# A change to a kernel

A Trainium2 kernel in Tile for eight cores. Each change is traced through the code before it is run; then its result is given, and at the end why.

## The inputs

From the reference program:

~~~python
D_MODEL = 2048
BATCH = 1
SEQ = 256
DEPTH = 1
MIX_WIDTH = D_MODEL
GDN_WIDTH = MIX_WIDTH // 2
POOL_WIDTH = MIX_WIDTH - GDN_WIDTH
GDN_HEAD_DIM = 128
GDN_HEADS = GDN_WIDTH // GDN_HEAD_DIM
CONV_K = 4
CHUNK = 64
POOL_WINDOWS = (2, 4, 8, 16)
POOL_GROUPS = len(POOL_WINDOWS)
POOL_GROUP_DIM = POOL_WIDTH // POOL_GROUPS
MEM_LEN = 256
XATTN_HEADS = 4
XATTN_HEAD_DIM = D_MODEL // XATTN_HEADS
D_FF = 4 * D_MODEL
IN_COLS = 4 * GDN_WIDTH + 2 * GDN_HEADS + POOL_WIDTH
DEEPNORM_ALPHA = (2.0 * DEPTH) ** 0.25
DEEPNORM_BETA = (8.0 * DEPTH) ** -0.25
LN_EPS = 1e-5
NORM_EPS = 1e-6
kernel_name = "hybrid_gdn_pool_deepnorm_layer"
~~~

The reference program's inputs, by name, type and shape, before any split over the cores:

~~~text
x: bfloat16 [1, 256, 2048]
mem: bfloat16 [1, 256, 2048]
w_in: bfloat16 [1, 2048, 5136]
conv_w: bfloat16 [1, 4, 3072]
a_log: bfloat16 [1, 8]
dt_bias: bfloat16 [1, 8]
gdn_norm_w: bfloat16 [1, 128]
pool_w: bfloat16 [1, 4, 256, 256]
pool_scale: bfloat16 [1, 1024]
w_out: bfloat16 [1, 2048, 2048]
ln1_g: bfloat16 [1, 2048]
ln1_b: bfloat16 [1, 2048]
xq_w: bfloat16 [1, 2048, 2048]
xk_w: bfloat16 [1, 2048, 2048]
xv_w: bfloat16 [1, 2048, 2048]
xo_w: bfloat16 [1, 2048, 2048]
ln2_g: bfloat16 [1, 2048]
ln2_b: bfloat16 [1, 2048]
w_up: bfloat16 [1, 2048, 8192]
w_down: bfloat16 [1, 8192, 2048]
ln3_g: bfloat16 [1, 2048]
ln3_b: bfloat16 [1, 2048]
~~~

## The kernel

This version passes the check below. Parts that the changes do not touch are left out, as marked.

~~~python
import math
import numpy as np
import ml_dtypes
import concourse.bass as bass
from concourse import mybir
BF = mybir.dt.bfloat16
F32 = mybir.dt.float32
ACT = mybir.ActivationFunctionType
ALU = mybir.AluOpType
AX = mybir.AxisListType
ALPHA = 2.0 ** 0.25
LN_EPS = 1e-5
# ... lines 13 to 32 left out
def _pack(parts, dt):
    offs, cols, o = {}, [], 0
# ... lines 35 to 40 left out
def _tables():
# ... lines 42 to 64 left out
    sc = np.zeros((128, 2))
    sc[0:16:2, 0] = 1.0 / 2048
    sc[1:16:2, 1] = 1.0 / 2048
    fp["selc"] = sc
    tf, foffs = _pack(fp, np.float32)
    core = np.zeros((8, 128, 10), np.float32)
    band = np.zeros((8, 256, 256), np.float32)
    t = np.arange(256)
    for k in range(8):
        core[k, :, k] = 1.0
        core[k, :, 8 + k % 2] = 1.0
        win = 2 << (k // 2)
        m = (t[:, None] <= t[None, :]) & (t[:, None] > t[None, :] - win)
        band[k] = m / np.minimum(t[None, :] + 1, win) - np.eye(256)
    return tb, offs, tf, foffs, core, band.astype(ml_dtypes.bfloat16), np.eye(128).astype(ml_dtypes.bfloat16)
def kernel(tc, ins, outs):
# ... lines 81 to 84 left out
    tf_d = nc.inline_tensor(tf, name="tbl_f")
    core_d = nc.inline_tensor(core_np, name="tbl_core")
    band_d = nc.inline_tensor(band_np, name="tbl_band")
    pid = nc.sync.partition_id()
    pair = nc.s_assert_within(pid >> 1, 0, 3)
    V, S, G, T = nc.vector, nc.scalar, nc.gpsimd, nc.tensor
    dma, gdma = nc.sync.dma_start, nc.gpsimd.dma_start
    ET = mybir.EngineType
    def copyS(out, in_, scale=1.0):
        return S.activation(out, in_, ACT.Identity, scale=scale)
    def copyV(out, in_):
        return V.tensor_copy(out, in_)
    def mm(out, lhsT, rhs, start=True, stop=True):
# ... lines 98 to 108 stand in the diff
                q[0] -= 1
            n -= 1
    def drain():
        while units or posts:
            fill(1)
    def job(fns, post, lag=4):
# ... lines 115 to 121 stand in the diff
            tc.manual_schedule(engines={ET.PE, ET.Activation, ET.DVE, ET.Pool, ET.SP}):
        def bankF(nm):
            return psF.tile([128, 512], F32, name=nm, tag="F")
        def bankC(nm):
            return psC.tile([128, 512], F32, name=nm, tag="C")
        def bankT(nm):
            return psT.tile([128, 1024], BF, name=nm, tag="T")
        identt = per.tile([128, 128], BF, name="identt")
        tbl = per.tile([128, tb.shape[1]], BF, name="tbl")
        tfl = per.tile([128, tf.shape[1]], F32, name="tfl")
        cor = per.tile([128, 10], F32, name="cor")
        ident = identt[:]
        def cb(k, p=128):
            o, n = offs[k]
            return tbl[0:p, o:o + n]
        def cf(k, p=128):
            o, n = foffs[k]
            return tfl[0:p, o:o + n]
        def bc(ap, n):
            return ap.unsqueeze(1).to_broadcast([128, n, 128])
        epc = per.tile([128, 4], F32, name="epc")
        S.preload_act_table_set("natural_log_exp_and_others")
        for n, e in enumerate((NORM_EPS, NORM_EPS, LN_EPS, 1.0)):
            V.memset(epc[:, n:n + 1], e)
        E_L2, E_RMS, E_LN, E_ONE = range(4)
        def powr(out, in_, eps, p):
            S.activation(out, in_, ACT.Ln, bias=epc[:, eps:eps + 1])
            S.activation(out, out, ACT.Exp, scale=p)
        wout = per.tile([128, 16, 256], BF, name="wout", tag="w3")
        xo = per.tile([128, 16, 256], BF, name="xo", tag="w2")
        wq = [per.tile([128, 16, 256], BF, name=f"wq{a}", tag=f"w{a}") for a in range(2)]
        Ka = per.tile([128, 8, 2, 256], BF, name="Ka")
        Va = per.tile([128, 8, 2, 256], BF, name="Va")
        U = per.tile([128, 8, 256], BF, name="U")
        Mg = per.tile([128, 8, 256], BF, name="Mg")
        Mp = per.tile([128, 8, 256], BF, name="Mp")
        H1 = per.tile([128, 16, 130], BF, name="H1")
        S1 = per.tile([16, 256], F32, name="S1")
        S2 = per.tile([16, 256], F32, name="S2")
        PT = per.tile([128, 8, 2, 128], BF, name="PT")
        H2 = per.tile([128, 16, 258], BF, name="H2")
        res = per.tile([128, 512], BF, name="res")
        rcv = [per.tile([128, 512], BF, name=f"rcv{j}") for j in range(8)]
        FG = [per.tile([128, 8, 256], BF, name=f"FG{j}") for j in range(2)]
        cols = per.tile([128, 128], F32, name="cols")
        xown = per.tile([128, 2, 256], BF, name="xown")
        Kh = per.tile([128, 4, 256], BF, name="Kh")
        lnr = per.tile([8, 4, 256], BF, name="lnr")
        shared = [Ka, Va, Mg, Mp, H1, S1, S2, PT, H2, res] + rcv + FG
        cctx = tc.collective(replica_groups=GROUPS, shared_outs=[t[:] for t in shared], sems=len(shared))
        with cctx as cc:
            sem_of = {id(t): cc.sems[n] for n, t in enumerate(shared)}
            def bcast(dst, src, tile_, **pat):
                s = sem_of[id(tile_)]
                inc = cc.remote_dma_broadcast_einops(dst, src, remote_sem=s, **pat)
                cc.wait_inc(s, inc, acquire=[dst])
            early = tc.sbuf_pool(name="early", bufs=1)
            ep = early.__enter__()
            wkt = {n: ep.tile([128, 16, 128], BF, name="w_" + n) for n in "kvqz"}
            wp = ep.tile([128, 16, 256], BF, name="wp")
# ... lines 182 to 188 stand in the diff
            pw = ep.tile([128, 2, 128], BF, name="pw")
            win = ins["w_in"][0]
            def wcols(start, n):
# ... lines 192 to 223 stand in the diff
                for j in range(8):
# ... lines 225 to 255 stand in the diff
            bas = ep.tile([128, 4], F32, name="bas")
            V.reduce_sum(bas[:], ba[:], AX.X)
            sc1f = ep.tile([128, 2], F32, name="sc1f")
            copyS(sc1f[:], sc1[:])
            bav = bas[:].rearrange("p (h c) -> p c h", c=2)
            sp = ep.tile([128, 2], F32, name="sp")
            spu = ep.tile([128, 6], F32, name="spu")
            V.tensor_scalar(spu[:, 0:2], bav[:, 1, :], sc1f[:, 1:2], None, ALU.add)
            V.tensor_scalar(spu[:, 2:4], spu[:, 0:2], -1.0, None, ALU.mult)
            V.tensor_tensor(spu[:, 2:4], spu[:, 0:2], spu[:, 2:4], ALU.min)
            ea = ep.tile([128, 1], F32, name="ea")
# ... lines 267 to 272 stand in the diff
            V.tensor_scalar(beta[:], beta[:], 1.0, None, ALU.add)
            V.reciprocal(beta[:], beta[:])
            V.tensor_scalar(nbeta[:], beta[:], -1.0, None, ALU.mult)
            V.scalar_tensor_tensor(sp[:], spu[:, 0:2], 0.0, spu[:, 4:6], ALU.max, ALU.add)
            graw = ep.tile([128, 2], F32, name="graw")
            V.tensor_scalar(graw[:], sp[:], ea[:], -1.0, ALU.mult, ALU.mult)
# ... lines 279 to 285 stand in the diff
                V.tensor_scalar(dB[:, h, :], ident, nbeta[:, h:h + 1], None, ALU.mult)
            eg = ep.tile([128, 4], F32, name="eg")
            S.activation(eg[:, 0:2], graw[:], ACT.Exp)
            V.tensor_tensor(eg[:, 2:4], eg[:, 0:2], nbeta[:], ALU.mult)
            MC = ep.tile([128, 2, 128], BF, name="MC")
            gB = ep.tile([128, 2, 128], BF, name="gB")
# ... lines 292 to 351 stand in the diff
            mm(p2[:, 0:128], gB[:, 1, :], cb("tri"), False, True)
            for e, (m, c) in enumerate((("low", 0), ("tri", 1))):
                mm(p2[:, 128 + e:129 + e], cb(m), ghl[:, c:c + 1], True, False)
                mm(p2[:, 128 + e:129 + e], cb(m), ghl[:, 2 + c:3 + c], False, True)
            MB = ep.tile([128, 2, 128], BF, name="MB")
            bes = ep.tile([128, 1], F32, name="bes")
# ... lines 358 to 394 stand in the diff
                state["ssq"] = norm("q", bankF)
            vb = ep.tile([128, 2, 128], BF, name="vb")
            def vtr():
                t = bankT("tr")
                for h in range(2):
                    T.transpose(t[:, h * 128:(h + 1) * 128], yy["v"][:, h * 128:(h + 1) * 128], ident)
                state["vt"] = t
            def vbs():
                for h in range(2):
                    V.tensor_scalar(vb[:, h, :], state["vt"][:, h * 128:(h + 1) * 128], beta[:, h:h + 1], None, ALU.mult)
            kdec = ep.tile([128, 128], BF, name="kdec")
            kbe = ep.tile([128, 128], BF, name="kbe")
            def ktr():
                t = bankT("tr")
                for h in range(2):
                    T.transpose(t[:, h * 128:(h + 1) * 128], kn[:, h * 128:(h + 1) * 128], ident)
                state["kt"] = t
            def kds():
                V.tensor_scalar(kdec[:], state["kt"][:, 0:128], ex2[:, 128:129], None, ALU.mult)
                V.tensor_scalar(kbe[:], state["kt"][:, 128:256], bes[:], None, ALU.mult)
            aT = ep.tile([128, 2, 128], BF, name="aT")
            qe = ep.tile([128, 128], BF, name="qe")
            def aqm():
                aq = bankF("aqp")
                for h in range(2):
                    hs = slice(h * 128, (h + 1) * 128)
                    mm(aq[:, hs], kn[:, hs], state["qn"][:, hs])
                state["aq"] = aq
            def aqs():
                V.scalar_tensor_tensor(aT[:], state["aq"][:, 0:256].rearrange("p (a b) -> p a b", a=2), sc, MB[:], ALU.mult, ALU.mult)
# ... lines 425 to 432 stand in the diff
            def ppm(h, kt):
                if kt == 0:
                    state["pp", h] = bankF("pp")
                mm(state["pp", h][:, 0:256], xT[:, kt, h * 128:(h + 1) * 128], wp[:, kt, :], kt == 0, kt == 15)
            def bandm(ct, h):
                if ct == 0 and h == 0:
                    state["pq"] = bankF("pq")
                mm(state["pq"][:, ct * 256:(ct + 1) * 256], pt_[:, h, ct * 128:(ct + 1) * 128], band[:, h, :], h == 0, h == 1)
            def pwm(ct):
                if ct == 0:
                    state["pm"] = bankF("pm")
                mm(state["pm"][:, 0:256], pw[:, ct, :], pld[:, ct, :], ct == 0, ct == 1)
            def pmpost():
                S.activation(mx[:], state["pm"][:, 0:256], ACT.Identity, scale=col(13))
                bcast(Mp[:], mx[:], Mp, repeat="R p f -> S p R f")
            def mtr(b, h, j):
                if j == 0:
                    state["mt"] = bankT("tr")
                for e in range(2):
                    kt = b * 8 + j + e
                    T.transpose(state["mt"][:, (j + e) * 128:(j + e + 1) * 128], mb[:, h, kt * 128:(kt + 1) * 128], ident)
            def mtpost(b, h):
                t = state["mt"]
                return lambda: evac(1, memT[:, b * 8:(b + 1) * 8, h * 128:(h + 1) * 128], t[:].rearrange("p (j c) -> p j c", j=8))
            kvs = ep.tile([128, 2, 2, 256], BF, name="kvs")
# ... lines 458 to 480 stand in the diff
                    evac(1, memT[:, b * 8:(b + 1) * 8, h * 128:(h + 1) * 128], state["mtb"].pop(0)[:].rearrange("p (j c) -> p j c", j=8))
                last = us[-1]
                def l2():
# ... lines 484 to 498 stand in the diff
            FILL = 5
            for s in lv:
                nxt = ep.tile([128, 2, 2, 128], BF, name="XX", tag="XX", bufs=2)
                ypt = ep.tile([128, 2, 128], BF, name="Yt", tag="Yt", bufs=2)
                for h in range(2):
                    yp = bankC("yp")
                    mm(yp[:, 0:128], ident, ident, True, False)
                    mm(yp[:, 0:128], AT[s][:, h, :], cur[h][:, 0, :], False, True)
                    cp(h, ypt[:, h, :], yp[:, 0:128])
                fill(FILL)
                for h in range(2):
                    xp = bankC("xp")
# ... lines 511 to 517 left out
                fill(FILL)
                cur = [nxt[:, 0], nxt[:, 1]]
            while "qn" not in state or "aq" not in state:
                fill(1)
            fill(5)
            uw = bankC("uw")
# ... lines 524 to 527 left out
            copyV(u1[:], uw[:, 0:128])
            copyS(nw2[:], uw[:, 128:256], scale=-1.0)
            fill(5)
            s1p = bankC("s1p")
            mm(s1p[:, 0:128], kdec[:], u1[:])
            s1 = ep.tile([128, 128], BF, name="s1")
            copyV(s1[:], s1p[:, 0:128])
            vnp = bankC("vnp")
            op = bankC("op")
            mm(vnp[:, 0:128], cur[1][:, 1, :], vb[:, 1, :], True, False)
            fill(5)
            mm(vnp[:, 0:128], nw2[:], s1[:], False, True)
            vn = ep.tile([128, 128], BF, name="vn")
            copyV(vn[:], vnp[:, 0:128])
            mm(op[:, 0:128], u1[:], aT[:, 0, :])
            mm(op[:, 128:256], s1[:], qe[:], True, False)
            fill(5)
            mm(op[:, 128:256], vn[:], aT[:, 1, :], False, True)
            osq = ep.tile([128, 256], BF, name="osq")
            S.activation(osq[:], op[:, 0:256], ACT.Square)
            ozz = ep.tile([128, 256], BF, name="ozz")
            V.tensor_tensor(ozz[:], op[:, 0:256], zz[:], ALU.mult)
            fill(5)
            msp = bankC("msp")
            mm(msp[:, 0:256], cb("mean128"), osq[:])
            rms = ep.tile([128, 256], F32, name="rms", tag="rs")
            powr(rms[:], msp[:, 0:256], E_RMS, -0.5)
            og = ep.tile([128, 256], BF, name="og")
# ... lines 556 to 582 stand in the diff
                for r in range(8):
                    mm(ph[i][:, 0:256], wout[:, r, i * 128:(i + 1) * 128], Mg[:, r, :], False, r == 7)
                V.scalar_tensor_tensor(h1p[:, i, :], xown[:, i, :], ALPHA, ph[i][:, 0:256], ALU.mult, ALU.add)
                S.activation(sq1[:, i, :], h1p[:, i, :], ACT.Square)
                V.tensor_scalar(src1[:, 0:2, i, 0:128], h1p[:, i, :].rearrange("p (t c) -> p t c", t=2), col(16 + i), None, ALU.mult)
            s1v = src1[:, :, :, 0:128]
            copyV(s1v[:, 2:4], s1v[:, 0:2])
            G.tensor_copy(s1v[:, 4:6], s1v[:, 0:2])
# ... lines 591 to 611 stand in the diff
            V.scalar_tensor_tensor(s1o[:], S1[:, 128:256], cor[0:16, 9:10], s1o[:], ALU.mult, ALU.add)
            pcs = bankC("pcs")
            mm(pcs[:, 0:128], cf("selm", 16), s1o[:])
            mm(pcs[:, 128:256], cf("selv", 16), s1o[:])
            mm(pcs[:, 256:258], s1o[:], cf("selc", 16))
            nmo = lp.tile([128, 128], F32, name="nmo")
            sdo = lp.tile([128, 128], F32, name="sdo")
            mv = lp.tile([128, 8], F32, name="mv")
# ... lines 620 to 622 left out
            powr(sdo[:], sdo[:], E_LN, 0.5)
            copyV(mv[:, 0:2], pcs[:, 256:258])
            V.tensor_tensor(mv[:, 2:3], mv[:, 0:1], mv[:, 0:1], ALU.mult)
            V.tensor_tensor(mv[:, 3:4], mv[:, 1:2], mv[:, 2:3], ALU.subtract)
            powr(mv[:, 5:6], mv[:, 3:4], E_LN, -0.5)
            V.tensor_scalar(mv[:, 5:6], mv[:, 5:6], 512.0 ** -0.5, None, ALU.mult)
            qT = lp.tile([128, 4, 128], BF, name="qT")
            for hc in range(4):
                pq_ = (bankF if hc % 2 else bankC)("pq")
                for kt in range(16):
                    mm(pq_[:, 0:130], wq[hc // 2][:, kt, (hc % 2) * 128:(hc % 2 + 1) * 128], H1[:, kt, :], kt == 0, kt == 15)
                gq = lp.tile([128, 2], F32, name="gq", tag="gq", bufs=2)
                qa = lp.tile([128, 128], F32, name="qa", tag="qa", bufs=2)
                copyS(gq[:], pq_[:, 128:130])
                V.scalar_tensor_tensor(qa[:], sdo[:], gq[:, 1:2], pq_[:, 0:128], ALU.mult, ALU.add)
                V.scalar_tensor_tensor(qT[:, hc, :], nmo[:], gq[:, 0:1], qa[:], ALU.mult, ALU.add)
            pS = bankC("pS")
            for hc in range(4):
                mm(pS[:, 0:256], qT[:, hc, :], Kh[:, hc, :], hc == 0, hc == 3)
            smx = lp.tile([128, 4], F32, name="smx")
            V.reduce_max(smx[:, 0:1], pS[:, 0:256], AX.X)
            V.tensor_scalar(smx[:, 1:2], smx[:, 0:1], mv[:, 5:6], -1.0, ALU.mult, ALU.mult)
            Pe = lp.tile([128, 256], F32, name="Pe")
            S.activation(Pe[:], pS[:, 0:256], ACT.Exp, bias=smx[:, 1:2], scale=mv[:, 5:6], accum_out=smx[:, 2:3])
            V.reciprocal(smx[:, 3:4], smx[:, 2:3])
            Pn = lp.tile([128, 256], BF, name="Pn")
            V.tensor_scalar(Pn[:], Pe[:], smx[:, 3:4], None, ALU.mult)
            t = bankT("tr")
            for m in range(2):
                T.transpose(t[:, m * 128:(m + 1) * 128], Pn[:, m * 128:(m + 1) * 128], ident)
# ... lines 653 to 658 stand in the diff
                    for ht in range(4):
                        mm(pu[:, mt * 256:(mt + 1) * 256], Va[:, 2 * hm + ht // 2, ht % 2, mt * 128:(mt + 1) * 128],
                           xo[:, 4 * hm + ht, :], ht == 0, ht == 3)
                evac(hm, U[:, 2 * hm:2 * hm + 2, :].rearrange("p a b -> p (a b)"), pu[:])
            def bstats(stt, nm):
                pb = bankC("pb")
                mm(pb[:, 0:256], cf("selm", 16), stt[:])
                mm(pb[:, 256:512], cf("selv", 16), stt[:])
                m = lp.tile([128, 256], F32, name=nm + "m")
                v = lp.tile([128, 256], F32, name=nm + "v")
                copyV(m[:], pb[:, 0:256])
                V.tensor_tensor(v[:], m[:], m[:], ALU.mult)
                V.scalar_tensor_tensor(v[:], v[:], -1.0, pb[:, 256:512], ALU.mult, ALU.add)
                return m, v
            m1, v1 = bstats(S1, "b1")
            r1 = lp.tile([128, 256], F32, name="r1")
            powr(r1[:], v1[:], E_LN, -0.5)
            ah1 = lp.tile([128, 2, 256], F32, name="ah1")
            agb = lp.tile([128, 4], F32, name="agb")
            V.tensor_scalar(agb[:], cols[:, 16:20], ALPHA, None, ALU.mult)
            for i in range(2):
                E = V if i == 0 else G
                E.tensor_tensor(ah1[:, i, :], h1p[:, i, :], m1[:], ALU.subtract)
                E.tensor_tensor(ah1[:, i, :], ah1[:, i, :], r1[:], ALU.mult)
                E.tensor_scalar(ah1[:, i, :], ah1[:, i, :], agb[:, i:i + 1], agb[:, 2 + i:3 + i], ALU.mult, ALU.add)
            for n in range(4):
                pl = bankF("pl")
                mm(pl[:, 0:256], cb("spread", 8), lnr[:, n, :])
                evac(n, lnb[:, n, :], pl[:, 0:256])
            h2p = lp.tile([128, 2, 256], BF, name="h2p")
            sq2 = lp.tile([128, 2, 256], BF, name="sq2")
            src2 = lp.tile([128, 2, 258], BF, name="src2")
            copyV(src2[:, :, 256:258], cols[:, 20:24].rearrange("p (g i) -> p i g", g=2))
            for i in range(2):
                px = bankC("px")
                n = 0
                for hm in range(4):
                    for mt in range(2):
                        mm(px[:, 0:256], U[:, 2 * hm + mt, i * 128:(i + 1) * 128], PT[:, 2 * hm:2 * hm + 2, mt, :], n == 0, n == 7)
                        n += 1
                V.tensor_tensor(h2p[:, i, :], px[:, 0:256], ah1[:, i, :], ALU.add)
                V.tensor_scalar(src2[:, i, 0:256], h2p[:, i, :], col(20 + i), None, ALU.mult)
                S.activation(sq2[:, i, :], h2p[:, i, :], ACT.Square)
            bcast(H2[:].rearrange("p (r i) c -> p r (i c)", r=8), src2[:].rearrange("p i c -> p (i c)"), H2, repeat="R p f -> S p R f")
            stats(h2p, sq2, S2, "st2")
            t = bankT("tr")
            for th in range(2):
                for i in range(2):
                    T.transpose(t[:, th * 256 + i * 128:th * 256 + (i + 1) * 128], h2p[:, i, th * 128:(th + 1) * 128], ident)
            srcr = lp.tile([128, 512], BF, name="srcr")
            copyS(srcr[:], t[:, 0:512])
            bcast(res[:], srcr[:], res, rearrange="R (S p) f -> S (R p) f")
            m2, v2 = bstats(S2, "b2")
            nm2 = lp.tile([128, 256], F32, name="nm2")
# ... lines 713 to 718 stand in the diff
                pu = (bankF if f % 2 else bankC)("pup")
                for kt in range(16):
                    mm(pu[:, 0:258], wup[f // 2][:, kt, (f % 2) * 128:(f % 2 + 1) * 128], H2[:, kt, :], kt == 0, kt == 15)
                gw = lp.tile([128, 2], F32, name="gw", tag="gw", bufs=3)
                copyS(gw[:], pu[:, 256:258])
                ta = lp.tile([128, 256], F32, name="ta", tag="ta", bufs=3)
                V.scalar_tensor_tensor(ta[:], sd2[:], gw[:, 1:2], pu[:, 0:256], ALU.mult, ALU.add)
                V.scalar_tensor_tensor(ta[:], nm2[:], gw[:, 0:1], ta[:], ALU.mult, ALU.add)
                V.scalar_tensor_tensor(ff[:, f, :], ta[:], 0.0, ta[:], ALU.max, ALU.mult)
            resf = lp.tile([128, 2, 2], F32, name="resf")
            jk = lp.tile([128, 256], F32, name="jk", tag="jk", bufs=2)
            for th in range(2):
                rv = res[:, th * 256:(th + 1) * 256]
                V.reduce_sum(resf[:, th, 0:1], rv, AX.X)
                S.activation(jk[:], rv, ACT.Square, accum_out=resf[:, th, 1:2])
            pr = bankC("pr")
            mm(pr[:, 0:4], cf("rowm"), resf[:].rearrange("p a b -> p (a b)"))
            rm = lp.tile([128, 2, 2], F32, name="rm")
            copyV(rm[:].rearrange("p a b -> p (a b)"), pr[:, 0:4])
            rr = lp.tile([128, 2, 4], F32, name="rr")
            r2 = []
            for th in range(2):
                V.tensor_tensor(rr[:, th, 0:1], rm[:, th, 0:1], rm[:, th, 0:1], ALU.mult)
                V.tensor_tensor(rr[:, th, 1:2], rm[:, th, 1:2], rr[:, th, 0:1], ALU.subtract)
                powr(rr[:, th, 2:3], rr[:, th, 1:2], E_LN, -0.5)
                powr(rr[:, th, 3:4], rr[:, th, 1:2], E_LN, -1.0)
                r = lp.tile([128, 256], F32, name=f"r2_{th}")
                V.tensor_scalar(r[:], res[:, th * 256:(th + 1) * 256], rm[:, th, 0:1], rr[:, th, 2:3], ALU.subtract, ALU.mult)
                G.tensor_tensor(r[:], r[:], lnb[:, 0, :], ALU.mult)
                G.tensor_tensor(r[:], r[:], lnb[:, 1, :], ALU.add)
# ... lines 749 to 759 left out
            for th in range(2):
# ... lines 761 to 779 left out
                fin = lp.tile([128, 256], BF, name=f"fin{th}")
# ... lines 781 to 786 left out
~~~

## The check

Each version is built for the chip and then run in the instruction-level simulator with its race detector on. The run must end, and the outputs must be finite and agree with the reference within bounds. A version can fail by a data race, a semaphore race, a deadlock, NaN or inf, wrong values, a read of memory that it has not written, or a refusal by the build. The simulator fills memory that was never written with NaN and refuses most reads of bytes that still belong to an earlier tile. Tile gives a tile its slot at its first write; tiles of one tag take their slots in the order in which the code first writes them, while other ready work may be reordered; a deadlock over slots is found when the kernel is built.

## Change 1, to the kernel above

~~~diff
--- before.py
+++ after.py
@@ -98,11 +98,15 @@
         return T.matmul(out, lhsT, rhs, start=start, stop=stop)
     def evac(n, out, in_):
         (copyS if n % 2 else copyV)(out, in_)
+    def gate(ap):
+        G.memset(ap, 0.0)
     units, posts = [], []
     def fill(n):
         while n > 0 and (units or posts):
-            if posts and (posts[0][0] <= 0 or not units):
-                posts.pop(0)[1]()
+            due = [q for q in posts if q[0] <= 0 or not units]
+            if due:
+                posts.remove(due[0])
+                due[0][1]()
                 continue
             units.pop(0)()
             for q in posts:
@@ -115,7 +119,8 @@
         last = fns[-1]
         def tail():
             last()
-            posts.append([lag, post])
+            for n, p in enumerate(post if isinstance(post, list) else [post]):
+                posts.append([lag + 3 * n, p])
         units.extend(fns[:-1] + [tail])
     with tc.sbuf_pool(name="per", bufs=1) as per, tc.psum_pool(name="psF", bufs=2) as psF, \
             tc.psum_pool(name="psT", bufs=2) as psT, tc.psum_pool(name="psC", bufs=4) as psC, \
@@ -182,7 +187,8 @@
             xT = ep.tile([128, 16, 256], BF, name="xT")
             xb = ep.tile([128, 2, 2048], BF, name="xb", tag="s0")
             memT = ep.tile([128, 16, 256], BF, name="memT")
-            xk = ep.tile([128, 16, 256], BF, name="xk", tag="xkv")
+            xk = ep.tile([128, 16, 256], BF, name="xk")
+            xv = ep.tile([128, 16, 256], BF, name="xv")
             wba = ep.tile([128, 16, 16], BF, name="wba")
             rows = ep.tile([128, 128], BF, name="rows")
             band = ep.tile([128, 2, 256], BF, name="band")
@@ -192,32 +198,26 @@
                 return win[:, bass.ds(start, n)].rearrange("(j p) c -> p j c", p=128)
             def wload(t, nm):
                 dma(out=t, in_=ins[nm][0].rearrange("(j p) c -> p j c", p=128))
+            sc1 = per.tile([128, 2], BF, name="sc1")
+            G.memset(rows[:], 0.0)
             dma(out=identt[:], in_=id_d[:, :])
             for b in range(2):
                 for h in range(2):
                     dma(out=xb[:, h, b * 1024:(b + 1) * 1024], in_=ins["x"][0, h * 128:(h + 1) * 128, b * 1024:(b + 1) * 1024])
-            dma(out=wba[:], in_=win[:, 4096:4112].rearrange("(j p) c -> p j c", p=128))
-            G.memset(rows[:], 0.0)
+            for j in range(2):
+                dma(out=wkt["k"][:, 8 * j:8 * j + 8, :], in_=win[j * 1024:(j + 1) * 1024, bass.ds(pid * 128 + 1024, 128)].rearrange("(j p) c -> p j c", p=128))
             dma(out=rows[0:12, :], in_=ins["conv_w"][0].rearrange("k (s c) -> k s c", s=3)[:, :, bass.ds(pid * 128, 128)])
             dma(out=cor[:], in_=core_d[bass.ds(pid, 1), :, :].rearrange("o p c -> (o p) c"))
-            for j in range(2):
-                dma(out=wkt["k"][:, 8 * j:8 * j + 8, :], in_=win[j * 1024:(j + 1) * 1024, bass.ds(pid * 128 + 1024, 128)].rearrange("(j p) c -> p j c", p=128))
-            sc1 = per.tile([128, 2], BF, name="sc1")
+            gdma(out=wba[:], in_=win[:, 4096:4112].rearrange("(j p) c -> p j c", p=128))
+            gdma(out=sc1[:, 0:1], in_=ins["a_log"][0:1, :].partition_broadcast(128))
+            gdma(out=sc1[:, 1:2], in_=ins["dt_bias"][0:1, :].partition_broadcast(128))
             gdma(out=rows[12:13, :], in_=ins["gdn_norm_w"][0:1, :])
             gdma(out=rows[13:14, :], in_=ins["pool_scale"][0:1, :])
             for n, nm in enumerate(("ln1_g", "ln1_b")):
                 gdma(out=rows[16 + 2 * n:18 + 2 * n, :], in_=ins[nm][0].rearrange("(a b) -> a b", b=128))
             for n, nm in enumerate(("ln2_g", "ln2_b")):
                 dma(out=rows[20 + 2 * n:22 + 2 * n, :], in_=ins[nm][0, bass.ds(pid * 256, 256)].rearrange("(a b) -> a b", b=128))
-            gdma(out=sc1[:, 0:1], in_=ins["a_log"][0:1, :].partition_broadcast(128))
-            gdma(out=sc1[:, 1:2], in_=ins["dt_bias"][0:1, :].partition_broadcast(128))
             dma(out=tbl[:], in_=tb_d[:, :])
-            dma(out=wkt["v"][:], in_=wcols(pid * 128 + 2048, 128))
-            dma(out=wkt["q"][:], in_=wcols(pid * 128, 128))
-            dma(out=wkt["z"][:], in_=wcols(pid * 128 + 3072, 128))
-            dma(out=wp[:], in_=wcols(pair * 256 + 4112, 256))
-            dma(out=band[:], in_=band_d[bass.ds(pid, 1), :, :].rearrange("o (h p) c -> p (o h) c", p=128))
-            dma(out=pw[:], in_=ins["pool_w"][0, 0].rearrange("(j p) c -> p j c", p=128))
             mb = ep.tile([128, 2, 2048], BF, name="mb", tag="s0")
             def tgroup(src, dst, b, h, n):
                 t = bankT("tr")
@@ -225,31 +225,83 @@
                     kt = b * 8 + j
                     T.transpose(t[:, j * 128:(j + 1) * 128], src[:, h, kt * 128:(kt + 1) * 128], ident)
                 evac(n, dst[:, b * 8:(b + 1) * 8, h * 128:(h + 1) * 128], t[:].rearrange("p (j c) -> p j c", j=8))
+            for b in range(2):
+                for h in range(2):
+                    tgroup(xb, xT, b, h, h)
+            yy, pads, pps, sqs = {}, {}, {}, {}
+            def pj(n, kt, pool=bankF):
+                if kt == 0:
+                    pps[n] = pool("pj")
+                mm(pps[n][:, 0:256], wkt[n][:, kt, :], xT[:, kt, :], kt == 0, kt == 15)
+            def padc(n):
+                copyV(pads[n][:, 3:259], pps[n][:, 0:256])
+            for n in "kvq":
+                pads[n] = ep.tile([128, 259], BF, name="pad_" + n)
+                G.memset(pads[n][:, 0:3], 0.0)
+            for kt in range(16):
+                pj("k", kt, bankC)
+            t = bankT("tr")
+            T.transpose(t[:, 0:128], rows[:], ident)
+            copyS(cols[:], t[:, 0:128])
+            padc("k")
+            def col(n):
+                return cols[:, n:n + 1]
+            dg = ep.tile([128, 12, 128], BF, name="dg")
+            def taps(s, E):
+                for j in range(4):
+                    E.tensor_scalar(dg[:, 4 * s + j, :], ident, col(3 * j + s), None, ALU.mult)
+            taps(1, V)
             pba = bankC("pba")
-            for b in range(2):
-                for h in range(2):
-                    tgroup(xb, xT, b, h, h)
             for h in range(2):
                 for kt in range(16):
                     mm(pba[:, h * 16:(h + 1) * 16], xT[:, kt, h * 128:(h + 1) * 128], wba[:, kt, :], kt == 0, kt == 15)
             for h in range(2):
                 dma(out=mb[:, h, :], in_=ins["mem"][0, h * 128:(h + 1) * 128, :])
             wload(xk[:], "xk_w")
+            dma(out=wkt["v"][:], in_=wcols(pid * 128 + 2048, 128))
+            dma(out=wkt["q"][:], in_=wcols(pid * 128, 128))
+            dma(out=wkt["z"][:], in_=wcols(pid * 128 + 3072, 128))
+            dma(out=wp[:], in_=wcols(pair * 256 + 4112, 256))
+            dma(out=band[:], in_=band_d[bass.ds(pid, 1), :, :].rearrange("o (h p) c -> p (o h) c", p=128))
+            dma(out=pw[:], in_=ins["pool_w"][0, 0].rearrange("(j p) c -> p j c", p=128))
             wload(wout[:], "w_out")
+            wload(xv[:], "xv_w")
             dma(out=xown[:], in_=xT[:, bass.ds(pid * 2, 2), :])
-            gdma(out=tfl[:], in_=tf_d[:, :])
-            for n, nm in enumerate(("ln2_g", "ln2_b", "ln3_g", "ln3_b")):
-                gdma(out=lnr[:, n, :], in_=ins[nm][0].rearrange("(a b) -> a b", a=8))
-            t = bankT("tr")
-            T.transpose(t[:, 0:128], rows[:], ident)
-            copyS(cols[:], t[:, 0:128])
-            def col(n):
-                return cols[:, n:n + 1]
-            dg = ep.tile([128, 12, 128], BF, name="dg")
-            def taps(s):
-                for j in range(4):
-                    G.tensor_scalar(dg[:, 4 * s + j, :], ident, col(3 * j + s), None, ALU.mult)
-            taps(1)
+            def cv(n, s, j, pool=bankF):
+                if j == 0:
+                    pps[n] = pool("pc")
+                mm(pps[n][:, 0:256], dg[:, 4 * s + j, :], pads[n][:, j:j + 256], j == 0, j == 3)
+            ths = {}
+            def silu(n, fin=None):
+                def a():
+                    ths[n] = ep.tile([128, 256], F32, name="th", tag="th", bufs=2)
+                    S.activation(ths[n][:], pps[n][:, 0:256], ACT.Exp, scale=-1.0)
+                def b():
+                    S.activation(ths[n][:], ths[n][:], ACT.Ln, bias=epc[:, E_ONE:E_ONE + 1])
+                def c():
+                    S.activation(ths[n][:], ths[n][:], ACT.Exp, scale=-1.0)
+                    yy[n] = ep.tile([128, 256], BF, name="y_" + n)
+                    V.tensor_tensor(yy[n][:], pps[n][:, 0:256], ths[n][:], ALU.mult)
+                    if fin:
+                        fin()
+                return [a, b, c]
+            def square(n):
+                sqs[n] = ep.tile([128, 256], BF, name="sq_" + n)
+                V.tensor_tensor(sqs[n][:], yy[n][:], yy[n][:], ALU.mult)
+            def norm(n, pool):
+                ss = pool("ss")
+                mm(ss[:, 0:256], cb("ones"), sqs[n][:])
+                return ss
+            def l2n(n, ss):
+                rs = ep.tile([128, 256], F32, name="rs_" + n, tag="rs")
+                powr(rs[:], ss[:, 0:256], E_L2, -0.5)
+                o = ep.tile([128, 256], BF, name="n_" + n)
+                V.tensor_tensor(o[:], yy[n][:], rs[:], ALU.mult)
+                return o
+            ks = silu("k")
+            for j in range(4):
+                cv("k", 1, j, bankC)
+            ks[0]()
             ba = ep.tile([128, 4, 8], F32, name="ba")
             V.tensor_tensor(ba[:], pba[:, 0:32].rearrange("p (a b) -> p a b", b=8),
                             cor[:, 0:8].unsqueeze(1).to_broadcast([128, 4, 8]), ALU.mult)
@@ -267,6 +319,7 @@
             beta = ep.tile([128, 2], F32, name="beta")
             S.activation(ea[:], sc1f[:, 0:1], ACT.Exp)
             S.activation(beta[:], bav[:, 0, :], ACT.Exp, scale=-1.0)
+            ks[1]()
             S.activation(spu[:, 4:6], spu[:, 2:4], ACT.Exp)
             S.activation(spu[:, 4:6], spu[:, 4:6], ACT.Ln, bias=epc[:, E_ONE:E_ONE + 1])
             nbeta = ep.tile([128, 2], F32, name="nbeta")
@@ -279,7 +332,9 @@
             ghl = ep.tile([128, 4], BF, name="ghl")
             copyV(ghl[:, 0:2], graw[:])
             V.tensor_tensor(ghl[:, 2:4], graw[:], ghl[:, 0:2], ALU.subtract)
-            gN = ep.tile([128, 4, 128], BF, name="gN")
+            ks[2]()
+            square("k")
+            gN = ep.tile([128, 4, 128], BF, name="gN", tag="gN")
             V.tensor_tensor(gN[:], bc(cb("low"), 4), ghl[:].unsqueeze(2).to_broadcast([128, 4, 128]), ALU.mult)
             dB = ep.tile([128, 2, 128], BF, name="dB")
             for h in range(2):
@@ -292,60 +347,15 @@
             for h in range(2):
                 G.tensor_scalar(MC[:, h, :], cb("m1"), eg[:, 2 + h:3 + h], None, ALU.mult)
             G.tensor_tensor(gB[:], bc(cb("ones"), 2), ghl[:].rearrange("p (l h) -> p l h", h=2)[:, :, 1:2].to_broadcast([128, 2, 128]), ALU.mult)
-            yy, pads, pps, sqs = {}, {}, {}, {}
-            for n in "kvq":
-                pads[n] = ep.tile([128, 259], BF, name="pad_" + n)
-                G.memset(pads[n][:, 0:3], 0.0)
-            def pj(n, kt, pool=bankF):
-                if kt == 0:
-                    pps[n] = pool("pj")
-                mm(pps[n][:, 0:256], wkt[n][:, kt, :], xT[:, kt, :], kt == 0, kt == 15)
-            def padc(n):
-                copyV(pads[n][:, 3:259], pps[n][:, 0:256])
-            def cv(n, s, j, pool=bankF):
-                if j == 0:
-                    pps[n] = pool("pc")
-                mm(pps[n][:, 0:256], dg[:, 4 * s + j, :], pads[n][:, j:j + 256], j == 0, j == 3)
-            def silu(n, eng):
-                th = ep.tile([128, 256], F32, name="th", tag="th", bufs=2)
-                y = ep.tile([128, 256], BF, name="y_" + n)
-                S.activation(th[:], pps[n][:, 0:256], ACT.Exp, scale=-1.0)
-                if eng:
-                    G.tensor_scalar(th[:], th[:], 1.0, None, ALU.add)
-                    V.reciprocal(th[:], th[:])
-                else:
-                    powr(th[:], th[:], E_ONE, -1.0)
-                V.tensor_tensor(y[:], pps[n][:, 0:256], th[:], ALU.mult)
-                yy[n] = y
-            def square(n):
-                sqs[n] = ep.tile([128, 256], BF, name="sq_" + n)
-                V.tensor_tensor(sqs[n][:], yy[n][:], yy[n][:], ALU.mult)
-            def norm(n, pool):
-                ss = pool("ss")
-                mm(ss[:, 0:256], cb("ones"), sqs[n][:])
-                return ss
-            def l2n(n, ss):
-                rs = ep.tile([128, 256], F32, name="rs_" + n, tag="rs")
-                powr(rs[:], ss[:, 0:256], E_L2, -0.5)
-                o = ep.tile([128, 256], BF, name="n_" + n)
-                V.tensor_tensor(o[:], yy[n][:], rs[:], ALU.mult)
-                return o
-            for kt in range(16):
-                pj("k", kt, bankC)
-            padc("k")
             p1 = bankC("p1")
             for h in range(2):
                 mm(p1[:, h * 128:(h + 1) * 128], gN[:, h, :], cb("tri"), True, False)
                 mm(p1[:, h * 128:(h + 1) * 128], gN[:, 2 + h, :], cb("tri"), False, True)
-            for j in range(4):
-                cv("k", 1, j, bankC)
             mm(p1[:, 256:512], cb("ones"), dB[:].rearrange("p a b -> p (a b)"))
             ex1 = ep.tile([128, 2, 128], BF, name="ex1")
             S.activation(ex1[:].rearrange("p a b -> p (a b)"), p1[:, 0:256], ACT.Exp)
             MA = ep.tile([128, 2, 128], BF, name="MA")
             V.tensor_tensor(MA[:].rearrange("p a b -> p (a b)"), ex1[:].rearrange("p a b -> p (a b)"), p1[:, 256:512], ALU.mult)
-            silu("k", False)
-            square("k")
             sc = 128.0 ** -0.5
             p2 = bankC("p2")
             mm(p2[:, 0:128], gB[:, 0, :], cb("tri"), True, False)
@@ -358,37 +368,9 @@
             qe_row = ep.tile([128, 128], BF, name="qe_row")
             ex2 = ep.tile([128, 130], F32, name="ex2")
             G.tensor_tensor(MB[:], ex1[:], bc(cb("tri"), 2), ALU.mult)
-            taps(2)
-            taps(0)
+            taps(2, G)
+            taps(0, G)
             kp, state = {}, {}
-            def silu_u(n):
-                return lambda: silu(n, True)
-            job([lambda kt=kt: pj("v", kt) for kt in range(16)], lambda: padc("v"))
-            fill(8)
-            ss = norm("k", bankC)
-            fill(5)
-            kn = l2n("k", ss)
-            KKp = bankC("KKp")
-            for h in range(2):
-                hs = slice(h * 128, (h + 1) * 128)
-                mm(KKp[:, hs], kn[:, hs], kn[:, hs])
-            KK = ep.tile([128, 2, 128], BF, name="KK")
-            copyV(KK[:].rearrange("p a b -> p (a b)"), KKp[:, 0:256])
-            LT = ep.tile([128, 2, 128], BF, name="LT")
-            V.tensor_tensor(LT[:], KK[:], MA[:], ALU.mult)
-            XX = ep.tile([128, 2, 2, 128], BF, name="XX0", tag="XX", bufs=2)
-            tmpx = ep.tile([128, 2, 2, 128], BF, name="tmpx")
-            V.tensor_tensor(tmpx[:, :, 0, :], KK[:], MC[:], ALU.mult)
-            V.tensor_tensor(tmpx[:, :, 1, :], LT[:], bc(cb("mt1"), 2), ALU.mult)
-            V.tensor_tensor(XX[:].rearrange("p a b c -> p (a b) c"), tmpx[:].rearrange("p a b c -> p (a b) c"), bc(ident, 4), ALU.add)
-            lv = (2, 4, 8, 16, 32, 64)
-            AT = {s: ep.tile([128, 2, 128], BF, name=f"AT{s}") for s in lv}
-            for s in lv:
-                (V if s == 2 else G).tensor_tensor(AT[s][:], LT[:], bc(cb(f"mt{s}"), 2), ALU.mult)
-            fill(3)
-            S.activation(ex2[:], p2[:, 0:130], ACT.Exp)
-            V.tensor_tensor(bes[:], beta[:, 1:2], ex2[:, 129:130], ALU.mult)
-            G.tensor_scalar(qe_row[:], ex2[:, 0:128], sc, None, ALU.mult)
             def setq():
                 state["qn"] = l2n("q", state["ssq"])
             def ssq():
@@ -425,8 +407,7 @@
                 G.tensor_tensor(qe[:], state["qn"][:, 128:256], qe_row[:], ALU.mult)
             zz = ep.tile([128, 256], BF, name="zz")
             def zpost():
-                silu("z", True)
-                G.tensor_scalar(zz[:], yy["z"][:], col(12), None, ALU.mult)
+                V.tensor_scalar(zz[:], yy["z"][:], col(12), None, ALU.mult)
             pt_ = ep.tile([128, 2, 256], BF, name="pt_")
             pld = ep.tile([128, 2, 256], BF, name="pld")
             mx = ep.tile([128, 256], BF, name="mx")
@@ -458,23 +439,13 @@
             def kvm(w, i, kt):
                 if i == 0 and kt == 0:
                     state["pk", w] = bankF("pk")
-                mm(state["pk", w][:, i * 256:(i + 1) * 256], (xk, state.get("xv"))[w][:, kt, i * 128:(i + 1) * 128], memT[:, kt, :], kt == 0, kt == 15)
+                mm(state["pk", w][:, i * 256:(i + 1) * 256], (xk, xv)[w][:, kt, i * 128:(i + 1) * 128], memT[:, kt, :], kt == 0, kt == 15)
             def kvpost(w):
                 evac(w + 1, kvs[:, w].rearrange("p a b -> p (a b)"), state["pk", w][:])
                 t_ = (Ka, Va)[w]
                 bcast(t_[:], kvs[:, w], t_, repeat="R p a f -> S p R a f")
                 if w == 0:
                     dma(out=Kh[:].rearrange("p (a b) c -> p a b c", a=2), in_=Ka[:, bass.ds(pair * 2, 2), :, :])
-            job([lambda kt=kt: pj("q", kt) for kt in range(16)], lambda: padc("q"))
-            job([lambda j=j: cv("v", 2, j) for j in range(4)], silu_u("v"))
-            job([ktr], kds)
-            job([lambda kt=kt: pj("z", kt) for kt in range(16)], zpost)
-            job([lambda j=j: cv("q", 0, j) for j in range(4)], lambda: (silu("q", True), square("q")))
-            job([vtr], vbs)
-            job([lambda kt=kt: ppm(0, kt) for kt in range(16)], lambda: copyS(pt_[:, 0, :], state["pp", 0][:, 0:256]))
-            job([ssq], setq)
-            job([lambda kt=kt: ppm(1, kt) for kt in range(16)], lambda: copyS(pt_[:, 1, :], state["pp", 1][:, 0:256]))
-            job([aqm], aqs)
             def memjob(b, h):
                 us = [lambda j=j: mtr(b, h, j) for j in range(0, 8, 2)]
                 def post():
@@ -484,15 +455,52 @@
                     last()
                     state.setdefault("mtb", []).append(state["mt"])
                 job(us[:-1] + [l2], post, 2)
-            memjob(0, 0)
+            for b in range(2):
+                for h in range(2):
+                    memjob(b, h)
+            kvu = [[lambda w=w, i=i, kt=kt: kvm(w, i, kt) for i in range(2) for kt in range(16)] for w in range(2)]
+            fill(6)
+            ss = norm("k", bankC)
+            fill(5)
+            kn = l2n("k", ss)
+            KKp = bankC("KKp")
+            for h in range(2):
+                hs = slice(h * 128, (h + 1) * 128)
+                mm(KKp[:, hs], kn[:, hs], kn[:, hs])
+            KK = ep.tile([128, 2, 128], BF, name="KK")
+            copyV(KK[:].rearrange("p a b -> p (a b)"), KKp[:, 0:256])
+            LT = ep.tile([128, 2, 128], BF, name="LT")
+            V.tensor_tensor(LT[:], KK[:], MA[:], ALU.mult)
+            XX = ep.tile([128, 2, 2, 128], BF, name="XX0", tag="XX", bufs=2)
+            tmpx = ep.tile([128, 2, 2, 128], BF, name="tmpx", tag="gN")
+            V.tensor_tensor(tmpx[:, :, 0, :], KK[:], MC[:], ALU.mult)
+            V.tensor_tensor(tmpx[:, :, 1, :], LT[:], bc(cb("mt1"), 2), ALU.mult)
+            V.tensor_tensor(XX[:].rearrange("p a b c -> p (a b) c"), tmpx[:].rearrange("p a b c -> p (a b) c"), bc(ident, 4), ALU.add)
+            lv = (2, 4, 8, 16, 32, 64)
+            AT = {s: ep.tile([128, 2, 128], BF, name=f"AT{s}") for s in lv}
+            for s in lv:
+                (V if s == 2 else G).tensor_tensor(AT[s][:], LT[:], bc(cb(f"mt{s}"), 2), ALU.mult)
+            fill(3)
+            S.activation(ex2[:], p2[:, 0:130], ACT.Exp)
+            V.tensor_tensor(bes[:], beta[:, 1:2], ex2[:, 129:130], ALU.mult)
+            G.tensor_scalar(qe_row[:], ex2[:, 0:128], sc, None, ALU.mult)
+            job([ktr], kds)
+            job(kvu[0], lambda: kvpost(0))
+            job([lambda kt=kt: pj("v", kt) for kt in range(16)], lambda: padc("v"))
+            job([lambda kt=kt: pj("q", kt) for kt in range(16)], lambda: padc("q"))
+            job([lambda j=j: cv("v", 2, j) for j in range(4)], silu("v"))
+            job([lambda kt=kt: pj("z", kt) for kt in range(16)], silu("z", zpost))
+            job([lambda j=j: cv("q", 0, j) for j in range(4)], silu("q", lambda: square("q")))
+            job([vtr], vbs)
+            job([lambda kt=kt: ppm(0, kt) for kt in range(16)], lambda: copyS(pt_[:, 0, :], state["pp", 0][:, 0:256]))
+            job([ssq], setq)
+            job([lambda kt=kt: ppm(1, kt) for kt in range(16)], lambda: copyS(pt_[:, 1, :], state["pp", 1][:, 0:256]))
+            job([aqm], aqs)
             job([lambda ct=ct, h=h: bandm(ct, h) for ct in range(2) for h in range(2)],
                 lambda: copyS(pld[:].rearrange("p a b -> p (a b)"), state["pq"][:]))
-            memjob(0, 1)
-            memjob(1, 0)
+            job(kvu[1][:8], lambda: None)
             job([lambda ct=ct: pwm(ct) for ct in range(2)], pmpost)
-            memjob(1, 1)
-            kvu = [[lambda w=w, i=i, kt=kt: kvm(w, i, kt) for i in range(2) for kt in range(16)] for w in range(2)]
-            job(kvu[0], lambda: kvpost(0))
+            job(kvu[1][8:], lambda: kvpost(1))
             cur = [XX[:, 0], XX[:, 1]]
             def cp(h, out, in_):
                 (copyV if h == 0 else copyS)(out, in_)
@@ -556,27 +564,38 @@
             V.tensor_tensor(og[:], ozz[:], rms[:], ALU.mult)
             bcast(Mg[:], og[:], Mg, repeat="R p f -> S p R f")
             wqv = ins["xq_w"][0].rearrange("(j p) (a c) -> p a j c", p=128, a=2)
+            gate(wq[0][0:1, 0, 0:1])
             for a in range(2):
                 dma(out=wq[a][:], in_=wqv[:, a])
-            xv = ep.tile([128, 16, 256], BF, name="xv", tag="xkv")
-            state["xv"] = xv
-            wload(xv[:], "xv_w")
             wload(xo[:], "xo_w")
+            gdma(out=tfl[:], in_=tf_d[:, :])
+            for n, nm in enumerate(("ln2_g", "ln2_b", "ln3_g", "ln3_b")):
+                gdma(out=lnr[:, n, :], in_=ins[nm][0].rearrange("(a b) -> a b", a=8))
             drain()
+            early.__exit__(None, None, None)
+            latec = tc.sbuf_pool(name="late", bufs=1, reuse_waits="tile")
+            lp = latec.__enter__()
+            wup = [lp.tile([128, 16, 256], BF, name=f"wup{j}") for j in range(4)]
+            wdn = []
+            def ldup(j):
+                dma(out=wup[j][:], in_=ins["w_up"][0, :, j * 256:(j + 1) * 256].rearrange("(j p) c -> p j c", p=128))
+            def lddn(j):
+                wdn.append(per.tile([128, 8, 512], BF, name=f"wdn{j}", tag=f"w{(0, 1, 3, 2)[j]}"))
+                dma(out=wdn[j][:], in_=ins["w_down"][0, :, j * 512:(j + 1) * 512].rearrange("(j p) c -> p j c", p=128))
             ph = [bankC("ph"), bankC("ph")]
             for i in range(2):
                 for r in range(8):
                     mm(ph[i][:, 0:256], wout[:, 8 + r, i * 128:(i + 1) * 128], Mp[:, r, :], r == 0, False)
-            h1p = per.tile([128, 2, 256], BF, name="h1p")
-            src1 = per.tile([128, 8, 2, 130], BF, name="src1")
-            sq1 = per.tile([128, 2, 256], BF, name="sq1")
+            h1p = lp.tile([128, 2, 256], BF, name="h1p")
+            src1 = lp.tile([128, 8, 2, 130], BF, name="src1")
+            sq1 = lp.tile([128, 2, 256], BF, name="sq1")
             copyV(src1[:, :, :, 128:130], cols[:, 16:20].rearrange("p (g i) -> p i g", g=2).unsqueeze(1).to_broadcast([128, 8, 2, 2]))
             def stats(hp_, sq, dst, nm):
                 ps = bankF("st")
                 for i in range(2):
                     mm(ps[0:2, 0:256], cb("e01")[:, 0:2], hp_[:, i, :], i == 0, False)
                     mm(ps[0:2, 0:256], cb("e01")[:, 2:4], sq[:, i, :], False, i == 1)
-                st = per.tile([2, 256], F32, name=nm)
+                st = lp.tile([2, 256], F32, name=nm)
                 copyV(st[:], ps[0:2, 0:256])
                 bcast(dst[:], st[:], dst, repeat="R p f -> S (R p) f")
             for i in range(2):
@@ -591,21 +610,10 @@
             S.activation(s1v[:, 6:8], s1v[:, 0:2], ACT.Identity)
             bcast(H1[:].rearrange("p (r i) c -> p r (i c)", r=8), src1[:].rearrange("p s i c -> p s (i c)"), H1, rearrange="R p S f -> S p R f")
             stats(h1p, sq1, S1, "st1")
-            job(kvu[1], lambda: kvpost(1))
-            drain()
-            early.__exit__(None, None, None)
-            latec = tc.sbuf_pool(name="late", bufs=1, reuse_waits="tile")
-            lp = latec.__enter__()
-            wup = [lp.tile([128, 16, 256], BF, name=f"wup{j}") for j in range(4)]
-            wdn = []
             ff = lp.tile([128, 8, 256], BF, name="ff")
             lnb = lp.tile([128, 4, 256], F32, name="lnb")
-            def ldup(j):
-                dma(out=wup[j][:], in_=ins["w_up"][0, :, j * 256:(j + 1) * 256].rearrange("(j p) c -> p j c", p=128))
-            def lddn(j):
-                wdn.append(per.tile([128, 8, 512], BF, name=f"wdn{j}", tag=f"w{(0, 1, 3, 2)[j]}"))
-                dma(out=wdn[j][:], in_=ins["w_down"][0, :, j * 512:(j + 1) * 512].rearrange("(j p) c -> p j c", p=128))
-            for j in range(4):
+            gate(wup[0][0:1, 0, 0:1])
+            for j in range(2):
                 ldup(j)
             s1o = lp.tile([16, 128], F32, name="s1o")
             V.tensor_scalar(s1o[:], S1[:, 0:128], cor[0:16, 8:9], None, ALU.mult)
@@ -653,6 +661,8 @@
             PTs = lp.tile([128, 256], BF, name="PTs")
             copyV(PTs[:], t[:, 0:256])
             bcast(PT[:].rearrange("p r a b -> p r (a b)"), PTs[:], PT, repeat="R p f -> S p R f")
+            gate(wup[2][0:1, 0, 0:1])
+            ldup(2)
             for hm in range(4):
                 pu = bankF("pu")
                 for mt in range(2):
@@ -713,6 +723,8 @@
             sd2 = lp.tile([128, 256], F32, name="sd2")
             V.tensor_scalar(nm2[:], m2[:], -1.0, None, ALU.mult)
             powr(sd2[:], v2[:], E_LN, 0.5)
+            gate(wup[3][0:1, 0, 0:1])
+            ldup(3)
             for j in range(4):
                 lddn(j)
             for f in range(8):
~~~

### Trace

1. Hunks in order.
   - `gate(ap)`: a Pool memset of one element. `fill` now takes the first due post of any in the list. `job` accepts a list of posts at lags 4, 7, 10.
   - `xk`, `xv` lose the shared tag `xkv` (+8192 B per partition in `early`).
   - Loads reordered; `sc1` and the `rows` memset moved up.
   - The k projection, its conv and its silu moved ahead of the gate arithmetic; `silu` split into three parts. `tmpx` joins tag `gN`.
   - Memory transposes and K projection queued first, then v, q, z and pool; the V projection (`kvu[1]`) is now inside the chain.
   - `early` closes sooner; `h1p`, `src1`, `sq1`, `st*` move from `per` to `late`. `wq`, `wup` loads gated and spread out.

2. Space. `per` loses 1024 + 4160 + 1024 + 2·1024 = 8256 B. `early` gains 8192 B for `xv` and loses 1024 B for `tmpx`. `late` gains the 8256 B that `per` lost. Neither peak grows.

3. Does `tmpx` overwrite `gN` too soon? `gN` is 4·128·2 = 1024 B, the same size. Its only readers are the `p1` matmuls, emitted before `tmpx` is written, so the DVE write waits on earlier PE work. No cycle.

4. C banks (4): pj k, pba, pc k, p1, p2, ss, KKp, yp. p2 takes pj k's bank (read by `padc("k")` earlier). ss takes pba's (read by `ba`). KKp takes pc k's (last read in `ks[2]()`). The first yp takes p1's (read by `ex1` and `MA`), the second ss's (read by the `Ln` in `l2n("k", ss)` before the loop). Each reader stands ahead of the reuse.

5. Inputs of the moved k part. `cols` needs `rows` and `identt`. The memset of `rows` precedes its DMAs in code, and every row DMA precedes the transpose. `taps(1, V)` follows `cols`. `mb` (tag `s0`) is loaded after the four `xb` groups. `sc1f` reads `sc1` after its two DMAs. These names are written before they are read.

6. Gates: `gate(wq[0][0:1, 0, 0:1])` writes two bytes that the following DMA overwrites. Both accesses name the same tile, so Tile orders the write-after-write. The operand is SBUF, legal for Pool.

7. The queue, in unit numbers. The memory jobs are 16 units; `fill(6)`, `fill(5)`, `fill(3)` consume 14. Remaining order: memory 15–16, ktr 17, kvu[0] 18–49, pj v 50–65, pj q 66–81, cv v 82–85, pj z 86–101, cv q 102–105, vtr 106, ppm0 107–122, ssq 123, ppm1 124–139, aqm 140, bandm 141–144, kvu[1][:8] 145–152, pwm 153–154, the rest 155–178. If the omitted lines in the level loop hold no extra fill, twelve fills reach unit 74, and the `while "qn" not in state ...` loop runs on to 140.

8. Timing of a post. `tail` appends `[lag + 3 * n, p]` inside `units.pop(0)()`. The loop `for q in posts:` with `q[0] -= 1` then runs after that same unit. A lag of 4 stands at 3 when the tail unit ends, so the post is emitted after three further units.

9. F banks (2): is there a deadlock at ppm0? `ppm(0, 0)` at 107 needs the bank of pj z, whose last reader is part c of `silu("z", zpost)`. That part has lag 10, stands at 9 after 101, and is emitted after 110, later than 107. PE stalls at 107. Ahead of part c on ACT and DVE stand z's b, q's a and `vbs`, which need only PE work up to unit 106 (vtr). The `th` slot for q was v's, finished during pj z. So DVE reaches part c, the bank frees, and PE goes on: a stall, not a cycle.

10. Data for the v, q and z jobs. `padc("v")` is emitted after 68, before cv v. `padc("q")` is emitted after 84, before cv q at 102. v's part c is emitted after 94, before vtr. q's part c with `square("q")` is emitted after 114, before ssq at 123. `setq` is emitted after 126, before aqm. Each product precedes its consumer.

11. Data for bandm. The removed text had `memjob(0, 0)`, four units, between `job([aqm], aqs)` and the bandm job. Now bandm follows aqm directly. Its units are `for ct in range(2) for h in range(2)`: 141 = (0,0), 142 = (0,1), 143 = (1,0), 144 = (1,1). Is `pt_[:, 1, :]` written before 142? Its only writer is ppm1's post, `lambda: copyS(pt_[:, 1, :], state["pp", 1][:, 0:256])`, with the default lag 4. Its counter is 3 after 139, 2 after 140 (aqm), 1 after 141, 0 after 142. It is emitted just before 143.

12. So unit 142 emits `mm(..., pt_[:, 1, 0:128], band[:, 1, :], ...)` before anything writes that half. The relation depends on the relative order of the jobs and on the lag of the post, not on where a fill ends. Could the new `due` list emit it sooner? No: it requires `q[0] <= 0 or not units`, the value is 1 before 142, and units remain. Tile builds dependencies in code order, so it makes the later copy wait for this matmul rather than the reverse. The half-0 copy came after 125, so `pt_` has its slot, but its second half has never been written and no other tile shares its tag.

13. Remaining places. `pld` is emitted after 147, before pwm at 153. pm takes a bank already freed. `kvpost(1)` falls in `drain()`, ahead of `early.__exit__`. `tfl` and `lnr` are loaded before their first uses.

14. Weighing. Bank waits and space hold. The fault in steps 11 and 12 is certain on every schedule: the (ct 0, h 1) band matmul takes its stationary operand from bytes never written. The simulator has NaN there, which would spread through `pq`, `pld` and `Mp`, but the unwritten read comes first. The forecast is a failure by that read, with NaN as its visible sequel if the read itself is not refused.

Verdict before the run: it reads memory that it has not written, or goes out of bounds (chance of passing: 4 in 100).

### Result

The version read memory that it had not written, or went out of bounds.

~~~text
concourse.bass_interp.WorkerFailure: Worker process crashed during simulation: 1 (exit code 1), 2 (exit code 1), 3 (exit code 1), 4 (exit code 1), 5 (exit code 1), 6 (exit code 1), 7 (exit code 1), 8 (exit code 1)
Worker 1 raised RuntimeError: Attempt to read data for sbuf tensor pt__404 (id: 90) accessed memory that's uninitialized
(The other workers' errors are in this exception's `raised`, and on stderr.)
~~~

## Trying a fix

Steps 11 and 12 already found this. The message names `pt__404`, the tile `pt_`: unit 142 reads `pt_[:, 1, 0:128]` while the copy comes after it. The repair must emit that copy before 142. Shortening the lag of ppm1's post does so and leaves every unit in place.

~~~diff
--- before.py
+++ after.py
@@ -495,5 +495,5 @@
             job([lambda kt=kt: ppm(0, kt) for kt in range(16)], lambda: copyS(pt_[:, 0, :], state["pp", 0][:, 0:256]))
             job([ssq], setq)
-            job([lambda kt=kt: ppm(1, kt) for kt in range(16)], lambda: copyS(pt_[:, 1, :], state["pp", 1][:, 0:256]))
+            job([lambda kt=kt: ppm(1, kt) for kt in range(16)], lambda: copyS(pt_[:, 1, :], state["pp", 1][:, 0:256]), 2)
             job([aqm], aqs)
             job([lambda ct=ct, h=h: bandm(ct, h) for ct in range(2) for h in range(2)],
~~~

With lag 2 the counter is 1 after unit 139 and 0 after 140, so the copy stands before 141 and both halves precede the band matmuls. Its source is complete after 139. Unit numbers, tiles and bank order stay the same; `pq` takes a bank whose reader is already emitted, and `pld` is still ready before 153. The remaining risk is a later fault, in the pool swap or the collectives, that the crash hid. Chance of passing: 85 in 100.

The patched version passed the check.

The pass confirms that the place of the copy was the fault: it now stands between `aqm` and `bandm(0, 0)`, so both halves are written before they are read. This cures the order without moving a job. It gives up two units of spacing between the last `ppm(1, kt)` and its copy. Units placed between `aqm` and the band job are another place to mend. The patched version was not run on a chip.

## Why change 1 failed

A value must be written in emitted order before it is read: dependencies follow code order, so a later writer waits for the reader and does not feed it. The rule comes from the code and the message. In the passing kernel the four units of `memjob(0, 0)` stood between `aqm` and `bandm`, and the copy came after two of them.

A chip would be harmed: the matmul would use whatever bytes lay there, and the pooled half would be wrong.

The trace in hindsight. The forecast of the trace was right, and steps 11 and 12 decided it; their counts hold. Step 1 is loose: it puts the whole silu of k ahead of the gate arithmetic, but only `ks[0]()` stands ahead of it, and `ks[1]()` and `ks[2]()` stand inside it. The finding did not rest on that. Step 7's figure of 74 rested on left-out loop lines, as it said; the finding did not need it.

Step 14's "Bank waits and space hold" covered a wait never traced: in the failing version `pq` at unit 141 comes before both `copyS` (after 142) and `aqs` (after 143) have been emitted to release a bank of `psF`. The copy is held behind 142, but `aqs` is not, so its bank can free. The message, a failure during simulation, shows that no build deadlock came first. It also settles the refusal of the read that step 14 left open. In the patched version the copy is emitted before 141, and the pass shows no second fault behind the first.

To carry over. When jobs whose results arrive through a lagged post are reordered, count the units between the producer's last unit and the first unit that reads the result; a removed job may have been the spacing that put the copy ahead of its reader.
